# A change to a kernel

A Trainium2 kernel in Tile. Each change is traced through the code before it is run; then its result is given, and at the end why.

## The inputs

From the reference program:

~~~python
D_MODEL = 1024
BATCH = 1
SEQ = 512
DEPTH = 1
GDN_HEADS = 8
GDN_DK = 128
GDN_DV = 128
GDN_CONV = 4
GDN_CHUNK = 64
FOX_HEADS = 8
FOX_DH = 128
FOX_BLOCK = 128
D_FF = 4 * D_MODEL
EPS = 1e-6
GDN_QK_W = GDN_HEADS * GDN_DK
GDN_V_W = GDN_HEADS * GDN_DV
FOX_W = FOX_HEADS * FOX_DH
IN_SPLITS = (GDN_QK_W, GDN_QK_W, GDN_V_W, GDN_V_W, GDN_HEADS, GDN_HEADS,
             FOX_W, FOX_W, FOX_W, FOX_HEADS, D_MODEL, D_MODEL)
N_IN = sum(IN_SPLITS)
kernel_name = "hybrid_gdn_fox_gated_merge_block"
_drawn_inputs = setup_inputs
def setup_inputs(seed: int = 0) -> dict:
    key = jax.random.key(seed)
    ks = jax.random.split(key, 20)
    f32 = jnp.float32
    def nrm(k, shape, fan_in):
        return jax.random.normal(k, shape, f32) * (fan_in ** -0.5)
    def gain(k, shape):
        return 1.0 + 0.02 * jax.random.normal(k, shape, f32)
    dt = jnp.exp(jax.random.uniform(ks[5], (DEPTH, GDN_HEADS), f32,
                                    minval=float(np.log(1e-3)), maxval=float(np.log(1e-1))))
    return {
        "x": jax.random.normal(ks[0], (BATCH, SEQ, D_MODEL), f32),
        "norm_mix_g": gain(ks[1], (DEPTH, D_MODEL)),
        "w_in": nrm(ks[2], (DEPTH, D_MODEL, N_IN), D_MODEL),
        "gdn_conv_w": nrm(ks[3], (DEPTH, GDN_CONV, 2 * GDN_QK_W + GDN_V_W), GDN_CONV),
        "gdn_a_log": jnp.log(jax.random.uniform(ks[4], (DEPTH, GDN_HEADS), f32, minval=1.0, maxval=16.0)),
        "gdn_dt_bias": dt + jnp.log(-jnp.expm1(-dt)),
        "gdn_norm_g": gain(ks[6], (DEPTH, GDN_DV)),
        "fox_q_norm_g": gain(ks[7], (DEPTH, FOX_DH)),
        "fox_k_norm_g": gain(ks[8], (DEPTH, FOX_DH)),
        "fox_f_bias": jax.random.uniform(ks[9], (DEPTH, FOX_HEADS), f32, minval=2.0, maxval=6.0),
        "w_proj_gdn": nrm(ks[10], (DEPTH, GDN_V_W, D_MODEL), GDN_V_W),
        "w_proj_fox": nrm(ks[11], (DEPTH, FOX_W, D_MODEL), FOX_W),
        "w_out": nrm(ks[12], (DEPTH, D_MODEL, D_MODEL), D_MODEL),
        "norm_mlp_g": gain(ks[13], (DEPTH, D_MODEL)),
        "w_up": nrm(ks[14], (DEPTH, D_MODEL, D_FF), D_MODEL),
        "w_down": nrm(ks[15], (DEPTH, D_FF, D_MODEL), D_FF),
    }
def setup_inputs(seed=0):
    import zlib
    import numpy as np
    out = dict(_drawn_inputs(seed))
    spreads = {}
    factors = {'norm_mix_g': 4.378,
     'gdn_norm_g': 8.0,
     'fox_q_norm_g': 8.0,
     'fox_k_norm_g': 8.0,
     'norm_mlp_g': 12.158}
    for name, (base, spread) in spreads.items():
        noise = np.random.default_rng([zlib.crc32(name.encode()), seed]).standard_normal(out[name].shape)
        drawn = base * np.exp(spread * noise) if base else spread * noise
        out[name] = __import__('jax').numpy.asarray(drawn.astype(out[name].dtype))
    for name, factor in factors.items():
        out[name] = (out[name] * factor).astype(out[name].dtype)
    return out
~~~

## The kernel

This version passes the check below. Parts that the changes do not touch are left out, as marked.

~~~python
from contextlib import ExitStack
import concourse.bass as bass
import concourse.tile as tile
from concourse import mybir
from concourse.masks import (make_causal_mask, make_identity,
                             make_lower_triangular, make_upper_triangular)
F32 = mybir.dt.float32
F32R = mybir.dt.float32r
AF = mybir.ActivationFunctionType
ALU = mybir.AluOpType
AX = mybir.AxisListType
PSUM = bass.MemoryType.PSUM
DRAM = bass.MemoryType.DRAM
P = 128
T = 512
D = 1024
KT = D // P
H = 8
NCH = T // P
EPS = 1e-6
NPG = 50
NACC = 12
NMM = 3
NZX = 5
DC = 2
NWARM = 10
NZ1 = 5
LA_NEW = 6
LA_RAW = 3
LA_SPLIT = 2
INV_STEP = 2500
def hybrid_block(tc, a, out):
    nc = tc.nc
    ctx = ExitStack()
    cp = ctx.enter_context(tc.tile_pool(name="cp", bufs=1))
    pgp = ctx.enter_context(tc.tile_pool(name="pgp", bufs=NPG))
    wraw = ctx.enter_context(tc.tile_pool(name="wraw", bufs=3))
    whl = ctx.enter_context(tc.tile_pool(name="whl", bufs=4))
    smp = ctx.enter_context(tc.tile_pool(name="smp", bufs=8))
    drp = ctx.enter_context(tc.tile_pool(name="drp", bufs=1, space=DRAM))
    mix = ExitStack()
    cm = mix.enter_context(tc.tile_pool(name="cm", bufs=1))
    rwp = mix.enter_context(tc.tile_pool(name="rwp", bufs=3))
    atp = mix.enter_context(tc.tile_pool(name="atp", bufs=1))
    sbp = mix.enter_context(tc.tile_pool(name="sbp", bufs=1))
    fxp = mix.enter_context(tc.tile_pool(name="fxp", bufs=2))
    psx = ExitStack()
    pmm = psx.enter_context(tc.tile_pool(name="pmm", bufs=NMM, space=PSUM))
    pat = psx.enter_context(tc.tile_pool(name="pat", bufs=8 - NMM, space=PSUM))
    n_names = [0]
    def nm(s):
        n_names[0] += 1
        return f"{s}_{n_names[0]}"
    TAGS = {"junk": 2, "proj": 3}
    TAGS_OF = {"relu": "proj", "z": "proj", "sg": "proj", "sq": "junk"}
    FOX_TAGS = ("bias", "p", "pTs")
    def page(dt=F32, s="pg"):
        if s in FOX_TAGS:
            return fxp.tile([P, T], dt, tag=s, name=nm(s))
        tag = TAGS_OF.get(s, s)
        if tag in TAGS:
            return pgp.tile([P, T], dt, tag=tag, name=nm(s), bufs=TAGS[tag])
        return pgp.tile([P, T], dt, tag="pg", name=nm(s))
    KEEP = ("ones", "expo", "ident", "c_norm_mlp_g", "rs_h", "ss_h")
    def const(shape, s, dt=F32):
        return (cp if s in KEEP else cm).tile(shape, dt, tag=s, name=s)
    def small(n, s="sm"):
        return smp.tile([P, n], F32, tag="sm", name=nm(s))
    def mmps(s="mm"):
        return pmm.tile([P, T], F32, tag="mm", name=nm(s))
    def atps(s="at"):
        return pat.tile([P, T], F32, tag="at", name=nm(s))
    def v3(ap, n):
        return ap.rearrange("p (a b) -> p a b", a=n)
    def bc(ap, n):
        return ap.unsqueeze(2).to_broadcast(list(ap.shape) + [n])
    def cs(c):
        return slice(c * P, (c + 1) * P)
    mm = nc.tensor.matmul
    vec, act, pool = nc.vector, nc.scalar, nc.gpsimd
    def transposes(src, s):
        pt = atps(s)
        for c in range(NCH):
            nc.tensor.transpose(pt[:, cs(c)], src[:, cs(c)], ident)
        return pt
    tasks = []
    def tick():
        for t in list(tasks):
            try:
                next(t)
            except StopIteration:
                tasks.remove(t)
    def finish(*which):
        while any(t in tasks for t in which):
            tick()
    def start(gen):
        tasks.append(gen)
        return gen
    seq = [("w_ab", 0)] + [("w_z", i) for i in range(NZ1)]
    for g in range(2):
        if g:
            seq += [("w_z", i) for i in range(NZ1, H)]
        seq += [("w_gdn", g * 12 + i) for i in range(12)]
        seq += [("w_fox", g * 12 + i) for i in range(12)]
    seq += [("w_ga", i) for i in range(KT)] + [("w_pg", i) for i in range(KT)]
    for i in range(KT):
        seq += [("w_gb", i), ("w_pf", i)]
    NC, NSUB = 4, 2
    ORDER = {"w_o": ("P1", "P5", "P6", "P2", "P3", "P7", "P4"), "w_u": ("P1", "P2", "P5", "P6", "P3", "P7", "P4"),
             "w_d": ("P1", "P5", "P6", "P3", "P7", "P2", "P4")}
    FACTOR = {"P1": (0, None), "P2": (3, None), "P5": (1, "P1"), "P6": (2, "P5"), "P3": (2, None), "P7": (1, "P3"),
              "P4": (3, "P6")}
    def product_units(w, c):
        return [(p, (w, c, s_)) for p in ORDER[w] for s_ in range(NSUB)]
    seq += product_units("w_o", 0)
    for c in range(NC):
        seq += product_units("w_u", c) + product_units("w_d", c)
    raws, units = {}, []
    pos = [0]
    factors = {}
    fresh = [None, None]
    def load(n):
        nme, i = seq[n]
        if nme in FACTOR:
            w, c, s_ = i
            q, old = FACTOR[nme]
            if old is None:
                raw = fresh[s_].tile([P, D], F32, tag="raw", name=nm("draw"))
                nc.sync.dma_start(raw, a[w][c, q, s_])
            else:
                raw = factors[old, i]
                nc.gpsimd.dma_start(raw, a[w][c, q, s_], accum_op=ALU.add)
            factors[nme, i] = raw
            raws[n] = raw, [slice(0, D)]
            return
        w = 256 if nme == "w_ab" else D
        raw = wraw.tile([P, D], F32, tag="raw", name=nm("raw"))
        cuts = [slice(0, 512), slice(512, D)] if 0 < n < 3 else [slice(0, w)]
        for c in cuts:
            nc.sync.dma_start(raw[:, c], a[nme][i][:, c])
        raws[n] = raw, cuts
    def prefetch_raw(n):
        for m in range(pos[0], min(len(seq), n)):
            if m not in raws:
                load(m)
    def prefetch_new(n):
        for m in range(pos[0], min(len(seq), n)):
            if m not in raws and seq[m][0] in FACTOR and FACTOR[seq[m][0]][1] is None and fresh[0]:
                load(m)
    def prefetch_split(n):
        while len(units) < min(len(seq), n):
            raw, cuts = raws[len(units)]
            hi = whl.tile([P, D], F32R, tag="hi", name=nm("hi"))
            if not units:
                h3 = v3(hi[:, 0:512], KT)
                r3 = v3(raw[:, 0:256], KT)
                act.copy(h3[:, :, 0:32], r3)
                vec.tensor_tensor(h3[:, :, 32:64], r3, h3[:, :, 0:32].bitcast(F32), op=ALU.subtract)
                units.append((hi, None))
                continue
            lo = whl.tile([P, D], F32R, tag="lo", name=nm("lo"))
            for c in cuts:
                act.copy(hi[:, c], raw[:, c])
                vec.tensor_tensor(lo[:, c], raw[:, c], hi[:, c].bitcast(F32), op=ALU.subtract)
            units.append((hi, lo))
    def unit(nme):
        n = pos[0]
        assert seq[n][0] == nme, (seq[n], nme)
        pos[0] += 1
        prefetch_raw(n + 1 + LA_RAW)
        prefetch_new(n + 1 + LA_NEW)
        prefetch_split(n + 1 + LA_SPLIT)
        return units[n]
    def dense(nme, rhi, rlo, cols=P):
        hi, lo = unit(nme)
        ps = mmps()
        o = ps[:cols, :]
        for k in range(KT):
            w = hi[:, k * cols:(k + 1) * cols]
            mm(o, w, rhi(k), start=(k == 0), stop=False)
            mm(o, w, rlo(k), start=False, stop=False)
        tick()
        for k in range(KT):
            mm(o, lo[:, k * cols:(k + 1) * cols], rhi(k), start=False, stop=(k == KT - 1))
        return ps
    def split(src, scale=None, dst=None):
        hi, lo = dst or (page(F32R, "hi")[:, :], page(F32R, "lo")[:, :])
        if scale is None:
            act.copy(hi, src)
            vec.tensor_tensor(lo, src, hi.bitcast(F32), op=ALU.subtract)
        else:
            act.activation(hi, src, AF.Copy, scale=scale)
            vec.scalar_tensor_tensor(lo, src, scale, hi.bitcast(F32),
                                     op0=ALU.mult, op1=ALU.subtract)
        return hi, lo
    ones = const([P, P], "ones")
    vec.memset(ones, 1.0)
    warm = const([P, 1], "warm")
    act.copy(warm, ones[:, 0:1])
    expo = const([P, 16], "expo")
    vec.memset(expo, -0.5)
# ... lines 202 to 204 left out
    for _ in range(NWARM):
        mm(pw[:, 0:P], ones, ones, start=True, stop=True)
    def small_in(name, shape, eng=None):
        t = const(shape, "c_" + name)
        (eng or nc.sync).dma_start(t, a[name])
        return t
    def small_row(name, n):
        t = const([P, n], "c_" + name)
        nc.sync.dma_start(t, a[name].partition_broadcast(P))
        return t
    mix_g = small_in("norm_mix_g", [P, KT], nc.gpsimd)
    xt = [page(s="x") for _ in range(KT)]
    for k in range(KT):
        nc.sync.dma_start(xt[k], a["xT"][k])
        if k < 2:
# ... lines 220 to 227 left out
    fk_g = small_in("fox_k_norm_g", [P, 1])
    mlp_g = small_in("norm_mlp_g", [P, KT])
    upper = const([P, P], "upper")
    make_upper_triangular(nc, upper, diag=True)
# ... lines 232 to 238 left out
    for b in range(4):
        act.copy(blk_id[b * 32:(b + 1) * 32, :], ident[b * 32:(b + 1) * 32, b * 32:(b + 1) * 32])
    fqs = const([P, 1], "fqs")
    pool.tensor_scalar(fqs, fq_g, float(P) ** -0.5, None, op0=ALU.mult)
    def rsq(dst, src):
        pool.tensor_tensor(dst, src, expo[:, 0:src.shape[-1]], op=ALU.pow)
    def sumsq(sqs):
        pss = atps("ss")
        for c in range(NCH):
            mm(pss[:, c * 64:(c + 1) * 64], sqs[:, cs(c)], ones[:, 0:64], start=True, stop=True)
        return pss
    def inv_rms(pss, rs, rb):
        for c in range(NCH):
            vec.tensor_scalar(rs[:, c:c + 1], pss[:, c * 64:c * 64 + 1], 1.0 / D, EPS, op0=ALU.mult, op1=ALU.add)
        rsq(rs, rs)
        yield
        prb = atps("rb")
        for c in range(NCH):
            mm(prb[:, cs(c)], rs[:, c:c + 1].to_broadcast([P, P]), ident, start=True, stop=True)
        act.copy(rb, prb)
    uhi, ulo = [page(F32R, "uhi") for _ in range(KT)], [page(F32R, "ulo") for _ in range(KT)]
    rs = const([P, NCH], "rs")
    rb = const([P, T], "rb")
    def xh(k):
        return xs[k][0]
    def xl(k):
        return xs[k][1]
    def uh(k):
        return uhi[k][:, :]
    def ul(k):
        return ulo[k][:, :]
    xs = []
    early = [(atp, "AT", 4), (sbp, "sub", 2)]
    spots = []
    for pool_, tag, n in early:
        t = pool_.tile([P, n * T], F32R, tag=tag, name=nm("xs"))
        spots += [t[:, i * T:(i + 1) * T] for i in range(n)]
    sqs = page(s="proj")
    for k in range(KT):
        xs.append(split(xt[k], mix_g[:, k:k + 1], dst=spots[2 * k:2 * k + 2] if k < 3 else None))
        if k < 2:
            prefetch_split(2 + k)
        sq = page(s="sq") if k else sqs
        act.activation(sq, xt[k], AF.Square)
        if k:
            vec.tensor_tensor(sqs, sqs, sq, op=ALU.add)
    first = [unit("w_ab"), unit("w_z"), unit("w_z")]
    fps = [mmps() for _ in first]
    for k in range(KT):
        w = first[0][0][:, k * 64:(k + 1) * 64]
        mm(fps[0][:64, :], w, xh(k), start=(k == 0), stop=False)
        mm(fps[0][:64, :], w, xl(k), start=False, stop=(k == KT - 1))
        for (hi, lo), o in zip(first[1:], fps[1:]):
            mm(o, hi[:, cs(k)], xh(k), start=(k == 0), stop=False)
            mm(o, hi[:, cs(k)], xl(k), start=False, stop=False)
            mm(o, lo[:, cs(k)], xh(k), start=False, stop=(k == KT - 1))
    pss = sumsq(sqs)
    def normalise():
        for k in range(KT):
            pool.tensor_tensor(xt[k], xt[k], rb, op=ALU.mult)
            split(xt[k], mix_g[:, k:k + 1], dst=(uh(k), ul(k)))
            if k % 2:
                yield
# ... lines 302 to 309 left out
    rowd = drp.tile([3, NCH, H, P], F32, tag="rowd", name="rowd")
    def rowc(t):
        return t[:, :].unsqueeze(1).to_broadcast([P, NCH, H])
    def gates(ps):
        abT = page(s="abT")
        act.copy(abT[:64, :], ps[:64, :])
        yield from inv_rms(pss, rs, rb)
        start(normalise())
# ... lines 318 to 330 left out
        ee = const([P, NCH, 16], "ee")
        vec.scalar_tensor_tensor(ee, yy, -1.0, yy, op0=ALU.mult, op1=ALU.min)
        act.activation(ee, ee, AF.Exp)
        yield
        vec.tensor_scalar(beta, beta, 1.0, None, op0=ALU.add)
        vec.reciprocal(beta, beta)
        zz = const([P, NCH, 16], "zz")
        vec.tensor_scalar(zz, ee, 2.0, None, op0=ALU.add)
        vec.reciprocal(zz, zz)
        vec.tensor_tensor(zz, zz, ee, op=ALU.mult)
        vec.tensor_tensor(ee, zz, zz, op=ALU.mult)
# ... lines 342 to 345 left out
        vec.scalar_tensor_tensor(pp, pp, 1.0, zz, op0=ALU.add, op1=ALU.mult)
        vec.tensor_scalar(yy, yy, 0.0, None, op0=ALU.max)
        vec.scalar_tensor_tensor(gf, pp, 2.0, yy, op0=ALU.mult, op1=ALU.add)
        vec.scalar_tensor_tensor(gf[:, :, 0:8], gf[:, :, 0:8], -1.0, rowc(aexp), op0=ALU.mult, op1=ALU.mult)
        vec.tensor_scalar(gf[:, :, 8:16], gf[:, :, 8:16], -1.0, None, op0=ALU.mult)
        act.copy(ghi, gf[:, :, 0:8])
        vec.tensor_tensor(glo, gf[:, :, 0:8], ghi[:, :, :].bitcast(F32), op=ALU.subtract)
        yield
        pc = atps("cum")
# ... lines 355 to 375 left out
        nc.sync.dma_start(rowd[:, :, :, :].rearrange("k c h t -> (k c h) t"), rowsT)
        vec.tensor_tensor(kds, tot[:, :, 0:8], cum[:, :, 0:8], op=ALU.subtract)
        act.activation(kds, kds, AF.Exp)
        act.activation(dec, tot[:, :, 0:8], AF.Exp)
        vec.scalar_tensor_tensor(nbe, beta, -1.0, rows[:, 0], op0=ALU.mult, op1=ALU.mult)
    def row_tile(src, v=None):
        t = rwp.tile([P, T], F32, tag="row", name=nm("row"))
        nc.sync.dma_start(v3(t[:, :], NCH) if v else t, src)
        return t
    def row_page(kind, h):
        return row_tile(rowd[kind, :, h, :].partition_broadcast(P), True)
    G = 4
    NI = G * NCH
    B = 32
    ssqa = const([P, NCH, H], "ssqa")
    omd = drp.tile([H, P, T], F32, tag="omd", name="omd")
    obd = drp.tile([H, P, T], F32, tag="obd", name="obd")
    def uppers(shape=(P, NCH, P)):
        return upper[:, :].unsqueeze(1).to_broadcast(list(shape))
    def decays(g, box, after=None):
        while after is not None and after in tasks:
            yield
        hs = range(g * G, g * G + G)
# ... lines 399 to 417 left out
        for h in hs:
            br = row_page(1, h)
            eb = page(s="eb")
            pool.tensor_tensor(eb, box[h][0], br, op=ALU.mult)
            box[h].append(eb)
            yield
    def project(h, j):
        ps = dense("w_gdn", uh, ul)
        cw = convw[:, h * 3 + j, :]
        y = page(s="conv")
        act.activation(y, ps, AF.Copy, scale=cw[:, 3:4])
        for i in (2, 1, 0):
            s = 3 - i
            vec.scalar_tensor_tensor(y[:, s:], ps[:, :T - s], cw[:, i:i + 1], y[:, s:],
                                     op0=ALU.mult, op1=ALU.add)
        act.activation(y, y, AF.Silu)
        return y
    def head(h, AT, q, k, v, box, res):
        pk = transposes(k, "ktm")
        junk = page(s="junk")
# ... lines 438 to 454 left out
        kT = page(s="kT")
        act.copy(kT, pk2)
        yield
        while len(box.get(h, ())) < 2:
            yield
        em, eb = box[h]
# ... lines 461 to 472 left out
        vec.tensor_tensor(am, pkq, em, op=ALU.mult)
        pool.tensor_tensor(q, q, er, op=ALU.mult)
        res[hi_] = (kT, q, kn, vb, am)
    HB = B // 2
    x_id = const([P, B * HB], "x_id")
    def invert(AT):
        bl = [slice(b * B, (b + 1) * B) for b in range(4)]
        dg = page(s="dg")
        for b in range(4):
            act.copy(v3(dg[bl[b], :], NI), AT[bl[b], :, bl[b]])
        yield
        E_ = sbp.tile([P, B * B], F32, tag="sub", name=nm("E"))
        vec.transpose(E_[:, :].rearrange("p (c d i) -> p c d i", c=B, d=2),
                      dg[:, :].rearrange("p (i c) -> p c i", i=NI).unsqueeze(2).to_broadcast([P, B, 2, NI]))
        X_ = page(s="X")
# ... lines 488 to 492 left out
        for j in range(B - 1):
            r, n = B - 1 - j, j // 2 + 1
            tmp = smp.tile([P, 144], F32, tag="tmp", name=nm("tmp"), bufs=2)
            t3 = tmp[:, 0:r * n].rearrange("p (a b) -> p a b", a=r)
            vec.tensor_tensor(t3, E3[:, j + 1:, j:j + 1].to_broadcast([P, r, n]),
                              X3[:, j:j + 1, 0:n].to_broadcast([P, r, n]), op=ALU.mult)
            vec.tensor_tensor(X3[:, j + 1:, 0:n], X3[:, j + 1:, 0:n], t3, op=ALU.subtract)
            w += 2 * (130 + r * n)
            if w > INV_STEP:
# ... lines 502 to 506 left out
        XT = page(s="XT")
# ... lines 508 to 510 left out
        X2 = sbp.tile([P, NI, 64], F32, tag="sub", name=nm("X2"))
        pool.memset(X2[0:32, :, 32:64], 0.0)
        act.copy(X2[0:32, :, 0:32], Xd3[0:32, :, :])
        act.copy(X2[32:64, :, 32:64], Xd3[32:64, :, :])
        yield
        qs = page(s="Q")
        for p in range(2):
            b0, b1 = bl[2 * p], bl[2 * p + 1]
            pq = atps("Qp")
            for i in range(NI):
                mm(pq[b1, i * B:(i + 1) * B], AT[b0, i, b1], Xd3[b0, i, :], start=True, stop=True)
            (vec.tensor_copy if p else act.copy)(qs[b1, :], pq[b1, :])
        for b in range(4):
            act.copy(AT[bl[b], :, bl[b]], XT3[bl[b], :, :])
        yield
        for p in range(2):
            b0, b1 = bl[2 * p], bl[2 * p + 1]
            pq = atps("Tp")
            for i in range(NI):
                mm(pq[b0, i * B:(i + 1) * B], qs[b1, i * B:(i + 1) * B], XT3[b1, i, :], start=True, stop=True)
            act.mul(AT[b0, :, b1], v3(pq[b0, :], NI), -1.0)
        pq = atps("Tq")
        for i in range(NI):
            mm(pq[bl[1], i * B:(i + 1) * B], XT3[bl[1], i, :], qs[bl[1], i * B:(i + 1) * B], start=True, stop=True)
        vec.tensor_scalar(X2[bl[1], :, 0:32], v3(pq[bl[1], :], NI), -1.0, None, op0=ALU.mult)
        yield
# ... lines 537 to 552 left out
    def scan(g, AT, hd):
        st = None
        for c in range(NCH):
# ... lines 556 to 568 left out
            vn = page(s="vn")
            act.copy(vn, pv)
            yield
            if c < NCH - 1:
# ... lines 573 to 576 left out
                if c == 0:
                    vec.tensor_copy(sn, pS)
                else:
                    for i in range(G):
                        vec.scalar_tensor_tensor(sn[:, cs(i)], st[:, cs(i)], dec[:, c, g * G + i:g * G + i + 1],
# ... lines 582 to 587 left out
            om = page(s="om")
            act.copy(om, po)
            junk = page(s="junk")
            act.activation(junk, om, AF.Square)
# ... lines 592 to 602 left out
    def group_chain(g, AT, hd, heads):
        while any(t in tasks for t in heads):
            yield
        yield from invert(AT)
        yield from scan(g, AT, hd)
    def gdn_group(g, box):
        AT = atp.tile([P, NI, P], F32, tag="AT", name=nm("AT"))
        hd = [None] * G
        hts = []
        for i in range(G):
            h = g * G + i
            ys = []
            for j in range(3):
                ys.append(project(h, j))
                tick()
            hts.append(start(head(h, AT, *ys, box, hd)))
        return start(group_chain(g, AT, hd, hts))
    fq = []
    hold = [False]
    def fox_worker():
        done = 0
        while done < H:
            if done >= len(fq):
                yield
                continue
            if hold[0]:
                yield
                continue
            h, qk, vt = fq[done]
            done += 1
            sq = small(16, "fss")
            for half in range(2):
# ... lines 635 to 656 left out
            yield
            while not vt:
                yield
            po = None
            st = {}
            for step in range(NCH + 2):
# ... lines 663 to 681 left out
                if 0 <= i < NCH:
# ... lines 683 to 689 left out
                    pTs = page(s="pTs")
                    act.copy(pTs[:, :n], pT[:, :n])
                    st[i] = pTs
                i = step - 2
                if 0 <= i < NCH:
                    if po is None:
                        po = atps("fo")
                    for c in range(i + 1):
                        mm(po[:, cs(i)], vt[0][:, cs(c)], st[i][:, cs(c)], start=(c == 0), stop=(c == i))
                yield
            o = page(s="ob")
            act.copy(o, po)
            nc.sync.dma_start(obd[h], o)
    def fox_pair(hp):
        vts = ([], [])
        for pn in range(3):
            us = [unit("w_fox"), unit("w_fox")]
            pg2 = [page(s="fqk"), page(s="fqk")]
            for t2 in range(2):
                ps = mmps("fx")
                for tb in (2 * t2, 2 * t2 + 1):
                    o = ps[:, (tb % 2) * 256:(tb % 2 + 1) * 256]
                    for k in range(KT):
                        w = us[k // 4][0][:, (k % 4) * 256:(k % 4 + 1) * 256]
                        mm(o, uhi[k][:, cs(tb)], w, start=(k == 0), stop=False)
                        mm(o, ulo[k][:, cs(tb)], w, start=False, stop=False)
                    for k in range(KT):
                        mm(o, uhi[k][:, cs(tb)], us[k // 4][1][:, (k % 4) * 256:(k % 4 + 1) * 256], start=False,
                           stop=(k == KT - 1))
                    if tb % 2 == 0:
                        tick()
                if pn < 2:
                    act.copy(pg2[t2], ps)
                else:
                    for j in range(2):
                        (vec.tensor_copy if j else act.copy)(
                            v3(pg2[j][:, 2 * t2 * P:(2 * t2 + 2) * P], 2), v3(ps[:, :], 2)[:, :, cs(j)])
                tick()
            if pn < 2:
                fq.append((2 * hp + pn, pg2, vts[pn]))
            else:
                vts[0].append(pg2[0])
                vts[1].append(pg2[1])
    gt = start(gates(fps[0]))
    tick()
    tick()
    zd = drp.tile([H, P, T], F32, tag="zd", name="zd")
    def zgate(h):
        if h < 2:
            ps = fps[1 + h]
        elif h < NZX:
            ps = dense("w_z", xh, xl)
        else:
            ps = dense("w_z", uh, ul)
        z = page(s="proj")
        if h < NZX:
            vec.tensor_tensor(z, ps, rb, op=ALU.mult)
            ps = z
        act.activation(z, ps, AF.Silu)
        nc.sync.dma_start(zd[h], z)
        tick()
    for h in range(NZ1):
        zgate(h)
    box = {}
    start(decays(0, box, gt))
    fw = start(fox_worker())
    ch0 = gdn_group(0, box)
    fox_pair(0)
    fox_pair(1)
    start(decays(1, box, ch0))
    for h in range(NZ1, H):
        zgate(h)
    hold[0] = True
    ch1 = gdn_group(1, box)
    hold[0] = False
    fox_pair(2)
    fox_pair(3)
    def lst(ts_, j):
        return lambda k: ts_[k][j]
    oa, sga = [], []
    def gate_gdn():
        zs = []
        for h in range(H):
            z = page(s="z")
            nc.sync.dma_start(z, zd[h])
            zs.append(z)
            if h % 4 == 3:
                yield
        for h in range(H):
            while h >= G and ch1 in tasks:
                yield
            om = row_tile(omd[h])
            yield
            pt = transposes(om, "omT")
            vec.scalar_tensor_tensor(zs[h], pt, gdn_g, zs[h], op0=ALU.mult, op1=ALU.mult)
            oa.append(split(zs[h]))
            yield
    gg = start(gate_gdn())
    for h in range(H):
        ps = dense("w_ga", uh, ul)
        sg = page(s="sga")
        act.copy(sg, ps)
        sga.append(sg)
        tick()
    finish(gg)
    ma = []
    finish(fw)
    for n in range(KT):
        act.activation(sga[n], sga[n], AF.Sigmoid)
    for n in range(KT):
        ps = dense("w_pg", lst(oa, 0), lst(oa, 1))
        vec.tensor_tensor(sga[n], ps, sga[n], op=ALU.mult)
        ma.append(sga[n])
        tick()
    obs = [split(row_tile(obd[h])) for h in range(H)]
    mix.close()
    fresh[:] = [wraw, ctx.enter_context(tc.tile_pool(name="draw", bufs=3))]
    accp = ctx.enter_context(tc.tile_pool(name="accp", bufs=NACC))
    def accpage(s):
        return accp.tile([P, T], F32, tag="acc", name=nm(s))
    def quarters(s):
        return [{(i, j): page(s=s) for j in range(2) for i in range(2)} for _ in range(NSUB)]
    def of_half(pg_, f):
        return pg_[:, f * 256:(f + 1) * 256]
    merged = quarters("m")
    for n in range(KT):
        s_, j, f = n // 4, n // 2 % 2, n % 2
        ps = dense("w_gb", uh, ul)
        sg = page(s="sg")
        act.activation(sg, ps, AF.Sigmoid)
        ps = dense("w_pf", lst(obs, 0), lst(obs, 1))
        vec.tensor_tensor(sg, ps, sg, op=ALU.mult)
        for i in range(2):
            pool.tensor_tensor(of_half(merged[s_][i, j], f), of_half(sg, i), of_half(ma[n], i), op=ALU.add)
    psx.close()
    pat = ctx.enter_context(tc.tile_pool(name="pall", bufs=8, space=PSUM))
    BANKS = {"P1": ("U", True), "P2": ("W", True), "P5": ("V", True), "P6": ("U", False), "P3": ("V", False),
             "P7": ("U", False), "P4": ("U", False)}
    accs = [[accpage("acc") for _ in range(2)] for _ in range(NCH)]
    for tb in range(NCH):
        for l in range(2):
            nc.sync.dma_start(accs[tb][l], a["x"][tb][:, l * T:(l + 1) * T])
    def act_forms(w, qs, res):
        s1 = [None] * NSUB
        for p in ORDER[w]:
            for s_ in range(NSUB):
                q = qs[s_]
                x = {"P1": (0, 0), "P2": (0, 1), "P4": (1, 1)}.get(p)
                if x is not None:
                    x = q[x]
                elif p == "P7":
                    x = q[1, 0]
                    vec.tensor_tensor(x, q[0, 0], x, op=ALU.subtract)
                else:
                    if p == "P5":
                        s1[s_] = accpage("s")
                    x = s1[s_]
                    if p == "P5":
                        vec.tensor_tensor(x, q[1, 0], q[1, 1], op=ALU.subtract)
                    elif p == "P6":
                        vec.tensor_tensor(x, x, q[0, 0], op=ALU.subtract)
                    else:
                        vec.tensor_tensor(x, q[0, 1], x, op=ALU.add)
                hi, lo = page(F32R, "shi"), page(F32R, "slo")
                act.copy(hi, x)
                vec.tensor_tensor(lo, x, hi[:, :].bitcast(F32), op=ALU.subtract)
                res[p, s_] = hi, lo
            yield
    def tokens_product(w, c, gen, forms, done):
        chains, left = {}, {(0, 0): 2, (0, 1): 2, (1, 1): 2, (1, 0): 2 if w == "w_o" else 1}
        def add(i, l, ps, op):
            for t in range(2):
                acc = accs[2 * i + t][l]
                vec.tensor_tensor(acc, acc, ps[t], op=op)
            left[i, l] -= 1
            if not left[i, l]:
                done(i, l)
        for n, p in enumerate(ORDER[w]):
            while len(forms) < NSUB * min(n + 3, len(ORDER[w])):
                next(gen, None)
            b, first = BANKS[p]
            if w == "w_o" and p == "P4":
                b, first = "X", True
            if first:
                chains[b] = [atps("down"), atps("down")]
            ps = chains[b]
            for s_ in range(NSUB):
                whi, wlo = unit(p)
                shi, slo = forms[p, s_]
                for f in range(2):
                    wh, wl = whi[:, f * T:(f + 1) * T], wlo[:, f * T:(f + 1) * T]
                    for t in range(2):
                        k = slice(f * 256 + t * P, f * 256 + (t + 1) * P)
                        last = s_ == NSUB - 1 and f == 1
                        mm(ps[t], shi[:, k], wh, start=first and s_ == 0 and f == 0, stop=False, skip_group_check=True)
                        mm(ps[t], slo[:, k], wh, start=False, stop=False, skip_group_check=True)
                        mm(ps[t], shi[:, k], wl, start=False, stop=last, skip_group_check=True)
                tick()
            if p in ("P1", "P2"):
                add(0, 0, ps, ALU.add)
            elif p == "P5":
                add(1, 1, ps, ALU.add)
            elif p == "P6":
                add(0, 1, ps, ALU.subtract)
            elif p == "P3":
                add(0, 1, ps, ALU.add)
            elif p == "P7":
                if w == "w_o":
                    add(1, 0, ps, ALU.add)
                add(1, 1, ps, ALU.subtract)
            else:
                add(1, 0, ps, ALU.add)
    hq = quarters("hq")
    hforms = {}
    hgen = act_forms("w_u", hq, hforms)
    rs_h = const([P, NCH], "rs_h")
    ss_h = const([P, NCH, 2], "ss_h")
    def normalise_h(i):
        sl = slice(2 * i, 2 * i + 2)
        for t in range(2):
            for l in range(2):
                junk = page(s="junk")
                act.activation(junk, accs[2 * i + t][l], AF.Square, accum_out=ss_h[:, 2 * i + t, l:l + 1])
        vec.tensor_tensor(rs_h[:, sl], ss_h[:, sl, 0], ss_h[:, sl, 1], op=ALU.add)
        vec.tensor_scalar(rs_h[:, sl], rs_h[:, sl], 1.0 / D, EPS, op0=ALU.mult, op1=ALU.add)
        rsq(rs_h[:, sl], rs_h[:, sl])
        yield
        for l in range(2):
            hn = []
            for t in range(2):
                x = page(s="proj")
                vec.tensor_scalar(x, accs[2 * i + t][l], rs_h[:, 2 * i + t:2 * i + t + 1], None, op0=ALU.mult)
                hn.append(x)
            yield
            for j in range(2):
                pt = atps("hnT")
                for f in range(2):
                    for t in range(2):
                        nc.tensor.transpose(pt[:, f * 256 + t * P:f * 256 + (t + 1) * P], hn[t][:, cs(2 * j + f)], ident)
                for f in range(2):
                    n = 4 * l + 2 * j + f
                    act.activation(of_half(hq[l][i, j], f), of_half(pt, f), AF.Copy, scale=mlp_g[:, n:n + 1])
            yield
        for _ in range(2 if i == 0 else 5):
            next(hgen)
            yield
    ready = [2, 2]
    def h_done(i, l):
        ready[i] -= 1
    def normalise():
        for i in range(2):
            while ready[i]:
                yield
            yield from normalise_h(i)
    ht = start(normalise())
    mforms = {}
    tokens_product("w_o", 0, act_forms("w_o", merged, mforms), mforms, h_done)
    while len(hforms) < 2 * NSUB:
        tick()
    def mlp_up(c):
        qs, chains, forms = quarters("act"), {}, {}
        gen = act_forms("w_d", qs, forms)
        def square(x):
            act.activation(x, x, AF.Square)
        for p in ORDER["w_u"]:
            b, first = BANKS[p]
            if first:
                chains[b] = [atps("up"), atps("up")]
            if p == "P5":
                finish(ht)
                if not forms:
                    next(gen)
            for s_ in range(NSUB):
                whi, wlo = unit(p)
                ps = chains[b][s_]
                for f in range(2):
                    o = of_half(ps, f)
                    for part, wx in ((0, whi), (1, whi), (0, wlo)):
                        for kb in range(4):
                            mm(o, wx[:, (2 * kb + f) * P:(2 * kb + f + 1) * P], of_half(hforms[p, kb // 2][part], kb % 2),
                               start=first and f == 0 and part == 0 and wx is whi and kb == 0, stop=wx is wlo and kb == 3,
                               skip_group_check=True)
                tick()
                q = qs[s_]
                if p == "P1":
                    act.copy(q[0, 0], ps)
                    continue
                elif p == "P2":
                    x = q[0, 0]
                    vec.tensor_tensor(x, x, ps, op=ALU.add)
                elif p == "P5":
                    act.copy(q[1, 1], ps)
                    continue
                elif p == "P6":
                    act.mul(q[0, 1], ps, -1.0)
                    continue
                elif p == "P3":
                    x = q[0, 1]
                    vec.tensor_tensor(x, x, ps, op=ALU.add)
                elif p == "P7":
                    x = q[1, 1]
                    vec.tensor_tensor(x, x, ps, op=ALU.subtract)
                elif p == "P4":
                    x = q[1, 0]
                    act.activation(x, ps, AF.Relu)
                    square(x)
                    continue
                act.activation(x, x, AF.Relu)
                square(x)
        return gen, forms
    def give(i, l):
        for tb in (2 * i, 2 * i + 1):
            nc.sync.dma_start(out[tb][:, l * T:(l + 1) * T], accs[tb][l])
    for c in range(NC):
        tokens_product("w_d", c, *mlp_up(c), give if c == NC - 1 else lambda i, l: None)
    assert not tasks and pos[0] == len(seq)
    ctx.close()
def _layout(inputs):
    import numpy as np
    f = {k: np.asarray(v) for k, v in inputs.items()}
    c = np.ascontiguousarray
    def units(w):
        n = w.shape[1] // P
        return c(w.reshape(KT, P, n, P).transpose(2, 1, 0, 3).reshape(n, P, D))
    w = f["w_in"][0]
    o = {}
    x = f["x"][0]
    o["xT"] = c(x.T.reshape(KT, P, T))
    ab = np.zeros((D, 32), w.dtype)
    ab[:, 0:16] = w[:, 4096:4112]
    ab[:, 16:24] = w[:, 7184:7192]
    o["w_ab"] = c(ab.reshape(KT, P, 32).transpose(1, 0, 2).reshape(1, P, KT * 32))
    qkv = w[:, 0:3072].reshape(D, 3, H, P).transpose(0, 2, 1, 3).reshape(D, 3072)
    o["w_gdn"] = units(qkv)
    o["conv"] = c(f["gdn_conv_w"][0].reshape(4, 3, H, P).transpose(3, 2, 1, 0).reshape(P, 24, 4))
    fx = w[:, 4112:7184].reshape(D, 3, H // 2, 2, P)
    pan = []
    for hp in range(H // 2):
        for j in range(2):
            pan.append(np.concatenate([fx[:, 0, hp, j], fx[:, 1, hp, j]], axis=1))
        pan.append(np.concatenate([fx[:, 2, hp, 0], fx[:, 2, hp, 1]], axis=1))
    pan = np.stack(pan)
    o["w_fox"] = c(pan.reshape(12, 2, 4, P, 256).transpose(0, 1, 3, 2, 4).reshape(24, P, D))
    o["w_z"] = units(w[:, 3072:4096])
    o["w_ga"] = units(w[:, 7192:8216])
    o["w_gb"] = units(w[:, 8216:9240])
    o["w_pg"] = units(f["w_proj_gdn"][0])
    o["w_pf"] = units(f["w_proj_fox"][0])
    quarters = ((0, 0), (0, 1), (1, 1), (1, 0))
    def tokens_quarters(w):
        n = w.shape[0] // D
        wq = w.reshape(n, 2, 2, 2, P, 2, T)
        return c(np.stack([wq[:, :, j, :, :, l] for j, l in quarters], 1).transpose(0, 1, 2, 4, 3, 5)
                 .reshape(n, 4, 2, P, D))
    o["w_o"] = tokens_quarters(f["w_out"][0])
    o["w_d"] = tokens_quarters(f["w_down"][0])
    wq = f["w_up"][0].reshape(2, 2, 2, P, 4, 2, 2, 2, P)
    o["w_u"] = c(np.stack([wq[:, j, :, :, :, :, l] for j, l in quarters], 0)
                 .transpose(4, 0, 5, 3, 1, 2, 6, 7).reshape(4, 4, 2, P, D))
    o["x"] = c(x.reshape(NCH, P, D))
    o["norm_mix_g"] = c(f["norm_mix_g"][0].reshape(KT, P).T)
    o["norm_mlp_g"] = c(f["norm_mlp_g"][0].reshape(KT, P).T)
    o["gdn_a_log"] = c(f["gdn_a_log"][0])
    o["gdn_dt_bias"] = c(f["gdn_dt_bias"][0])
    o["fox_f_bias"] = c(f["fox_f_bias"][0])
    for n in ("gdn_norm_g", "fox_q_norm_g", "fox_k_norm_g"):
        o[n] = c(f[n][0].reshape(P, 1))
    return o
def kernel(**inputs):
    import numpy as np
    import concourse.bacc as _bacc
    from concourse.bass_utils import run_bass_kernel_spmd as _run
    arrays = _layout(inputs)
    nc = _bacc.Bacc("TRN2", target_bir_lowering=False, num_devices=1)
    aps = {n: nc.dram_tensor(n, v.shape, mybir.dt.from_np(v.dtype), kind="ExternalInput").ap()
           for n, v in arrays.items()}
    out = nc.dram_tensor("out", (NCH, P, D), F32, kind="ExternalOutput").ap()
# ... lines 1067 to 1071 left out
~~~

## The check

Each version is built for the chip and then run in the instruction-level simulator with its race detector on. The run must end, and the outputs must be finite and agree with the reference within bounds. A version can fail by a data race, a semaphore race, a deadlock, NaN or inf, wrong values, a read of memory that it has not written, or a refusal by the build. The simulator fills memory that was never written with NaN and refuses most reads of bytes that still belong to an earlier tile. Tile gives a tile its slot at its first write; tiles of one tag take their slots in the order in which the code first writes them, while other ready work may be reordered; a deadlock over slots is found when the kernel is built. The race detector takes semaphore waits and drains, with what follows from them, as order. Queue order serves between TensorE's matmuls and transposes, except in the row-tile case below; on another engine it does not order a compute instruction's write after an earlier compute instruction's read, whatever the distance. It also counts as data races, when nothing orders them, two engines on one PSUM bank and 32-partition quadrant, reads included; two matmuls from different row tiles of one tiling mode into one bank and quadrant; and two Pool instructions in which different Q7 cores both read or both write the same 16 partitions, the cores being counted from each operand's start partition. A wait on an engine's compute instruction covers its earlier compute instructions. Most reads of SBUF or PSUM bytes last written under another tensor's name are refused, padding included.

## Change 1, to the kernel above

~~~diff
--- before.py
+++ after.py
@@ -103,8 +103,7 @@
         seq += [("w_gdn", g * 12 + i) for i in range(12)]
         seq += [("w_fox", g * 12 + i) for i in range(12)]
     seq += [("w_ga", i) for i in range(KT)] + [("w_pg", i) for i in range(KT)]
-    for i in range(KT):
-        seq += [("w_gb", i), ("w_pf", i)]
+    seq += [("w_gb", i) for i in range(KT)] + [("w_pf", i) for i in range(KT)]
     NC, NSUB = 4, 2
     ORDER = {"w_o": ("P1", "P5", "P6", "P2", "P3", "P7", "P4"), "w_u": ("P1", "P2", "P5", "P6", "P3", "P7", "P4"),
              "w_d": ("P1", "P5", "P6", "P3", "P7", "P2", "P4")}
@@ -802,6 +801,7 @@
         ma.append(sga[n])
         tick()
     obs = [split(row_tile(obd[h])) for h in range(H)]
+    mg = []
     mix.close()
     fresh[:] = [wraw, ctx.enter_context(tc.tile_pool(name="draw", bufs=3))]
     accp = ctx.enter_context(tc.tile_pool(name="accp", bufs=NACC))
@@ -811,16 +811,51 @@
         return [{(i, j): page(s=s) for j in range(2) for i in range(2)} for _ in range(NSUB)]
     def of_half(pg_, f):
         return pg_[:, f * 256:(f + 1) * 256]
+    def act_forms(w, q, res, s_):
+        for p in ORDER[w]:
+            x = {"P1": (0, 0), "P2": (0, 1), "P4": (1, 1)}.get(p)
+            if x is not None:
+                x = q[x]
+            elif p == "P7":
+                x = q[1, 0]
+                vec.tensor_tensor(x, q[0, 0], x, op=ALU.subtract)
+            elif p == "P5":
+                x = s1 = accpage("s")
+                vec.tensor_tensor(x, q[1, 0], q[1, 1], op=ALU.subtract)
+            elif p == "P6":
+                x = s1
+                vec.tensor_tensor(x, x, q[0, 0], op=ALU.subtract)
+            else:
+                x = s1
+                vec.tensor_tensor(x, q[0, 1], x, op=ALU.add)
+            hi, lo = page(F32R, "shi"), page(F32R, "slo")
+            act.copy(hi, x)
+            vec.tensor_tensor(lo, x, hi[:, :].bitcast(F32), op=ALU.subtract)
+            res[p, s_] = hi, lo
+            yield
+    def make(forms, gens, *products):
+        for p in products:
+            for s_ in range(NSUB):
+                while (p, s_) not in forms:
+                    next(gens[s_])
     merged = quarters("m")
+    mforms = {}
+    mgens = [act_forms("w_o", merged[s_], mforms, s_) for s_ in range(NSUB)]
+    for n in range(KT):
+        ps = dense("w_gb", uh, ul)
+        sg = page(s="sgb")
+        act.activation(sg, ps, AF.Sigmoid)
+        mg.append(sg)
+        tick()
     for n in range(KT):
         s_, j, f = n // 4, n // 2 % 2, n % 2
-        ps = dense("w_gb", uh, ul)
-        sg = page(s="sg")
-        act.activation(sg, ps, AF.Sigmoid)
         ps = dense("w_pf", lst(obs, 0), lst(obs, 1))
+        sg = mg[n]
         vec.tensor_tensor(sg, ps, sg, op=ALU.mult)
         for i in range(2):
             pool.tensor_tensor(of_half(merged[s_][i, j], f), of_half(sg, i), of_half(ma[n], i), op=ALU.add)
+        for _ in range(2 if n >= 4 else 0):
+            next(mgens[0], None)
     psx.close()
     pat = ctx.enter_context(tc.tile_pool(name="pall", bufs=8, space=PSUM))
     BANKS = {"P1": ("U", True), "P2": ("W", True), "P5": ("V", True), "P6": ("U", False), "P3": ("V", False),
@@ -829,33 +864,7 @@
     for tb in range(NCH):
         for l in range(2):
             nc.sync.dma_start(accs[tb][l], a["x"][tb][:, l * T:(l + 1) * T])
-    def act_forms(w, qs, res):
-        s1 = [None] * NSUB
-        for p in ORDER[w]:
-            for s_ in range(NSUB):
-                q = qs[s_]
-                x = {"P1": (0, 0), "P2": (0, 1), "P4": (1, 1)}.get(p)
-                if x is not None:
-                    x = q[x]
-                elif p == "P7":
-                    x = q[1, 0]
-                    vec.tensor_tensor(x, q[0, 0], x, op=ALU.subtract)
-                else:
-                    if p == "P5":
-                        s1[s_] = accpage("s")
-                    x = s1[s_]
-                    if p == "P5":
-                        vec.tensor_tensor(x, q[1, 0], q[1, 1], op=ALU.subtract)
-                    elif p == "P6":
-                        vec.tensor_tensor(x, x, q[0, 0], op=ALU.subtract)
-                    else:
-                        vec.tensor_tensor(x, q[0, 1], x, op=ALU.add)
-                hi, lo = page(F32R, "shi"), page(F32R, "slo")
-                act.copy(hi, x)
-                vec.tensor_tensor(lo, x, hi[:, :].bitcast(F32), op=ALU.subtract)
-                res[p, s_] = hi, lo
-            yield
-    def tokens_product(w, c, gen, forms, done):
+    def tokens_product(w, c, gens, forms, done):
         chains, left = {}, {(0, 0): 2, (0, 1): 2, (1, 1): 2, (1, 0): 2 if w == "w_o" else 1}
         def add(i, l, ps, op):
             for t in range(2):
@@ -865,8 +874,7 @@
             if not left[i, l]:
                 done(i, l)
         for n, p in enumerate(ORDER[w]):
-            while len(forms) < NSUB * min(n + 3, len(ORDER[w])):
-                next(gen, None)
+            make(forms, gens, *ORDER[w][:n + 3])
             b, first = BANKS[p]
             if w == "w_o" and p == "P4":
                 b, first = "X", True
@@ -901,7 +909,7 @@
                 add(1, 0, ps, ALU.add)
     hq = quarters("hq")
     hforms = {}
-    hgen = act_forms("w_u", hq, hforms)
+    hgens = [act_forms("w_u", hq[s_], hforms, s_) for s_ in range(NSUB)]
     rs_h = const([P, NCH], "rs_h")
     ss_h = const([P, NCH, 2], "ss_h")
     def normalise_h(i):
@@ -930,8 +938,8 @@
                     n = 4 * l + 2 * j + f
                     act.activation(of_half(hq[l][i, j], f), of_half(pt, f), AF.Copy, scale=mlp_g[:, n:n + 1])
             yield
-        for _ in range(2 if i == 0 else 5):
-            next(hgen)
+        for p in ORDER["w_u"][:2] if i == 0 else ORDER["w_u"][2:]:
+            make(hforms, hgens, p)
             yield
     ready = [2, 2]
     def h_done(i, l):
@@ -942,13 +950,12 @@
                 yield
             yield from normalise_h(i)
     ht = start(normalise())
-    mforms = {}
-    tokens_product("w_o", 0, act_forms("w_o", merged, mforms), mforms, h_done)
+    tokens_product("w_o", 0, mgens, mforms, h_done)
     while len(hforms) < 2 * NSUB:
         tick()
     def mlp_up(c):
         qs, chains, forms = quarters("act"), {}, {}
-        gen = act_forms("w_d", qs, forms)
+        gens = [act_forms("w_d", qs[s_], forms, s_) for s_ in range(NSUB)]
         def square(x):
             act.activation(x, x, AF.Square)
         for p in ORDER["w_u"]:
@@ -957,8 +964,7 @@
                 chains[b] = [atps("up"), atps("up")]
             if p == "P5":
                 finish(ht)
-                if not forms:
-                    next(gen)
+                make(forms, gens, "P1")
             for s_ in range(NSUB):
                 whi, wlo = unit(p)
                 ps = chains[b][s_]
@@ -996,7 +1002,7 @@
                     continue
                 act.activation(x, x, AF.Relu)
                 square(x)
-        return gen, forms
+        return gens, forms
     def give(i, l):
         for tb in (2 * i, 2 * i + 1):
             nc.sync.dma_start(out[tb][:, l * T:(l + 1) * T], accs[tb][l])
~~~

### Trace

1. Hunks in order.
 - `seq`: `w_gb`/`w_pf` go from interleaved to eight of one, then eight of the other.
 - `mg = []` is added before `mix.close()`.
 - `act_forms` moves up and handles one half `s_` per generator; `make` is new.
 - The merge loop becomes two loops, with sigmoid results in pages named "sgb" and up to two `next(mgens[0], None)` calls per trip from n=4.
 - The old `act_forms` is removed.
 - `tokens_product`, `normalise_h` and `mlp_up` take generator lists and call `make`.
 - The bufs counts, PSUM pools and matmul flags are not edited.

2. Weight order. `unit` asserts `seq[n][0] == nme`. After the w_pg units, the new `seq` holds w_gb 0..7, then w_pf 0..7. The first loop calls `dense("w_gb", uh, ul)` eight times and the second calls `dense("w_pf", ...)` eight times. The total is still 16, so w_o starts at the same position. `load` uses the index in the tuple, so the right panel is fetched. `prefetch_raw`, `prefetch_new` and `prefetch_split` work by position: P1 loads into `fresh[0]` and `fresh[1]` are triggered by the same unit calls as before, all after `fresh[:]` is set. The order of first writes in `wraw`, `draw` and `whl` is therefore unchanged.

3. Where does "sgb" land? `TAGS_OF` lists "sg" but not "sgb", and "sgb" is not in `TAGS`, so it uses tag "pg" with 50 slots. All eight stay live until the second loop. Could the pages overflow into a cycle? Live in the w_gb loop:
 - `uhi`, `ulo`: 16
 - `obs` hi and lo: 16
 - `ma` (the `sga` pages): 8
 - `mg`: 8
 The sum is 48. The `oa` pages (16) must go first, because `obs` cannot fit beside them (16+8+16+16 = 56). Their last readers are the w_pg matmuls, which need no `obs` or `mg` page. The eight sigmoid writes therefore find slots.

4. Merged pages come next. `quarters("m")` only names tiles; the first writes are in the second loop, two per even n. At n=0 the 48 pages plus 2 reach 50 even with `uhi`/`ulo` still held. At n=2 two more are wanted, which needs a release: `uhi`/`ulo` were last read by `dense("w_gb", uh, ul)` at trip 7, earlier in code and on TensorE. Those matmuls depend on weights, PSUM slots and the `mg` sigmoids that free PSUM, and on no merged page. After that release 16 slots come back, so no cycle forms here.

5. Forms made early. From n=4, two `next` calls per trip give n=4: P1, P5; n=5: P6, P2; n=6: P3, P7; n=7: P4, then exhaustion, absorbed by `None`. Each form takes 2 "pg" pages. An upper count at n=7, ignoring frees of merged[0], is obs 16 + forms 14 + merged 8 + ma and mg 2 each at most = 42. Under 50.

6. Is merged[0] complete when first read? With `s_ = n // 4`, `j = n // 2 % 2`, `f = n % 2`: n=0 and 1 write both halves of [0,0] and [1,0]; n=2 and 3 write both halves of [0,1] and [1,1]. The first `next` is at the end of n=4, so every half of `merged[0]` has been written. The GpSimd writes and the VectorE/ScalarE reads go through tracked tiles, so Tile places the waits.

7. Algebra inside the generator. P5 sets `x = s1 = accpage("s")` to q10−q11; P6 subtracts q00; P3 forms q01 + s1. P7 overwrites q[1,0] after P5 read it. `ORDER` puts P5 before P6, P3 and P7 in all three products, so `s1` is bound before use and matches the old formula.

8. `accp` slots. The w_o half-0 `s` tile is now written before the eight `accs` tiles, where formerly all `accs` came first. 1 + 8 + 1 (half 1) = 10 of `NACC = 12`. Each `s` is free after its P3 form. Both w_o P3 forms are made at index 2 (`ORDER[w][:5]`), while `normalise_h(0)` starts after (0,1) reaches zero at index 4, so the w_u pair comes later. `accp` itself is opened before its first use, and after `mix.close()`.

9. `make` and exhaustion. It calls bare `next(gens[s_])` only while `(p, s_)` is missing. Each generator stores the form before its yield and covers all of `ORDER[w]`, so `StopIteration` cannot escape, not even inside `normalise_h`. For `mgens[0]` all seven keys exist already; only `mgens[1]` advances, in the window n+3.

10. Later products. `make(forms, gens, *ORDER[w][:n + 3])` loops p outside and s_ inside, the same emission order as the removed loop for w_d and w_u. `make(hforms, hgens, p)` per yield replaces one `next(hgen)`; 2 for i=0, 5 for i=1. In `mlp_up`, `make(forms, gens, "P1")` runs at P5, after P2 finished q[0,0] with Relu and Square. The w_d peak (hforms 28, act 8, three products × 4 = 12) is 48. In w_o, half 0's 14 pages, half 1's at most 14 and merged[1] 4 stay well below 50.

11. The added operations on engines. Every `pt`/`ps` bank use is still through `mmps`, three banks, read by ScalarE or VectorE after the chain's stop; Tile serializes engines on a bank, and the Trainium skill's PSUM page makes that needed, since simultaneous accesses to one bank and quadrant are an error. GpSimd's adds read `sg`, `ma` and write `merged`, all SBUF, in line with the same page's ban on GpSimd touching PSUM. The extra `tick()` meets an empty task list: `finish(gg)` and `finish(fw)` ran, and `gate_gdn` waited for `ch1`.

12. Weighing. No place above leads to a fault. The riskiest new access is the eight long-lived "sgb" pages in the 50-slot "pg" tag; the 48-page count, with `uhi`/`ulo` released by the last `dense("w_gb", uh, ul)` before more merged pages are needed, closes it. The next riskiest, the early reads of `merged[0]`, is closed by `2 if n >= 4 else 0`. The forecast is that the version passes.

Verdict before the run: it passes the check (chance of passing: 90 in 100).

### Result

The version passed the check.

## Why change 1 passed

A near version deadlocked:

~~~text
DeadlockException: Deadlock detected!
Tile draw_1230_6688 (needed by I-6689, InstDMACopy from kernel.py::128) is waiting for a slot of tag 'raw' of pool 'draw' (bufs=3); all of that tag's slots are held by draw_1138_6252, draw_1198_6518, draw_1208_6563.
Tile sg_1103_6012 (needed by I-6013, InstActivation from kernel.py::847) is waiting for a slot of tag 'proj' of pool 'pgp' (bufs=3); all of that tag's slots are held by sg_1088_5913, sg_1093_5946, sg_1098_5979.
Tile hi_1125_6148 (needed by I-6150, InstTensorCopy from kernel.py::162) is waiting for a slot of tag 'hi' of pool 'whl' (bufs=4); all of that tag's slots are held by hi_1105_6016, hi_1110_6049, hi_1115_6082, hi_1120_6115.
[cut]
~~~

From that version to this one:

~~~diff
--- before.py
+++ after.py
@@ -19,5 +19,5 @@
 NCH = T // P
 EPS = 1e-6
-NPG = 52
+NPG = 50
 NACC = 12
 NMM = 3
@@ -844,5 +844,5 @@
     for n in range(KT):
         ps = dense("w_gb", uh, ul)
-        sg = page(s="sg")
+        sg = page(s="sgb")
         act.activation(sg, ps, AF.Sigmoid)
         mg.append(sg)
~~~

It could most easily have broken at the eight sigmoid results. `mg.append(sg)` keeps each one alive until `sg = mg[n]` in the second loop, after all eight `w_gb` products. `sg = page(s="sgb")` keeps that safe: "sgb" is in neither `TAGS_OF` nor `TAGS`, so the pages come from tag "pg", with `NPG = 50` slots. There 16 `uhi`/`ulo`, 16 `obs`, 8 `ma` and 8 `mg` make 48.

The near version wrote `page(s="sg")`, which `TAGS_OF` sends to "proj", with 3 slots. Its message names this: `sg_1103_6012` waits for 'proj', held by `sg_1088_5913`, `sg_1093_5946` and `sg_1098_5979`. The fourth sigmoid needs a release that only the `w_pf` loop brings, and that loop's products follow the remaining `w_gb` ones. The 'hi' and 'raw' waits are likely consequences: the fourth product's PSUM is not drained, so later units back up.

In the kernel before the change, "sg" was safe in 3 slots because each trip merged its page before the next trip's sigmoid. The rule comes from the code and the message: a tag's live pages may not exceed its slots when the release depends on the waiting write or on work that must follow it. The other differing line, `NPG`, 52 against 50, plays no part in the 'proj' wait. The deadlock was found at build time.

On a chip. No chip run of this version is shown, and a pass in the simulator leaves that open.

The trace in hindsight. Step 3 decided it: "sgb" lands in "pg", where the 48 live pages fit.

Statements in steps 8 and 11 are false. Step 8: "Both `w_o` P3 forms are made at index 2". Half 0's is made in the merge loop at n=6, as step 5 itself lists; only half 1's is made at index 2. The count of 10 still bounds `accp`. Step 11: "Every `pt`/`ps` bank use is still through `mmps`, three banks". After `psx.close()` the changed products take `atps("down")` and `atps("up")`, and `hnT` too, from the 8-bank `pall`.

Step 11's empty task list leans partly on left-out lines of `decays` and `gates`. The pass settles the slot doubts of steps 3, 4, 5, 8 and 10 for the build.

To carry over. When a loop is split so that results of the first part are all kept for the second, look up which tag each page name resolves to and compare its slots with the number of results held at once.
